# A change to a kernel

A Trainium2 kernel in raw Bass. Each change is traced through the code before it is run; then its result is given, and at the end why.

## The inputs

From the reference program:

~~~python
D_MODEL = 1024
BATCH = 1
SEQ = 1024
DEPTH = 1
DEC_BATCH = 1
DEC_SEQ = 512
PAST_LEN = 128
N_META = 16
GRID_W = 64
HEAD_DIM = 64
NA_HEADS = 8
NA_WIDTH = NA_HEADS * HEAD_DIM
NA_MAX_KH = 8
NA_KW = 16
DIFF_HEADS = 4
DIFF_WIDTH = DIFF_HEADS * 2 * HEAD_DIM
MIX_WIDTH = NA_WIDTH + DIFF_WIDTH
PROJ_WIDTH = 3 * NA_WIDTH + 3 * DIFF_WIDTH
Q_BLOCK = 128
ROPE_THETA = 10000.0
N_EXPERTS = 16
EC_CAPACITY_FACTOR = 2
D_FF_EXPERT = 2048
RMS_EPS = 1e-6
SUBLN_EPS = 1e-5
kernel_name = 'hymba_na_diffattn_ec_encoder'
_drawn_inputs = setup_inputs
def setup_inputs(seed: int = 0) -> dict:
    key = jax.random.key(seed)
    ks = jax.random.split(key, 20)
    f32 = jnp.float32
    nrm = lambda k, shape, s: jax.random.normal(k, shape, f32) * s
    return {
        'x_prompt': nrm(ks[0], (BATCH, SEQ, D_MODEL), 1.0),
        'x_sample': nrm(ks[1], (DEC_BATCH, DEC_SEQ, D_MODEL), 1.0),
        'meta_tokens': nrm(ks[2], (N_META, D_MODEL), 1.0),
        'norm_mix': 1.0 + nrm(ks[3], (DEPTH, D_MODEL), 0.01),
        'w_in': nrm(ks[4], (DEPTH, D_MODEL, PROJ_WIDTH), D_MODEL ** -0.5),
        'na_rpb': nrm(ks[5], (DEPTH, NA_HEADS, 2 * NA_MAX_KH - 1, 2 * NA_KW - 1), 0.02),
        'na_meta_bias': nrm(ks[6], (DEPTH, NA_HEADS, N_META), 0.02),
        'lambda_q1': nrm(ks[7], (DEPTH, HEAD_DIM), 0.1),
        'lambda_k1': nrm(ks[8], (DEPTH, HEAD_DIM), 0.1),
        'lambda_q2': nrm(ks[9], (DEPTH, HEAD_DIM), 0.1),
        'lambda_k2': nrm(ks[10], (DEPTH, HEAD_DIM), 0.1),
        'diff_subln': 1.0 + nrm(ks[11], (DEPTH, 2 * HEAD_DIM), 0.01),
        'w_out': nrm(ks[12], (DEPTH, MIX_WIDTH, D_MODEL), MIX_WIDTH ** -0.5),
        'norm_ffn': 1.0 + nrm(ks[13], (DEPTH, D_MODEL), 0.01),
        'w_router': nrm(ks[14], (DEPTH, D_MODEL, N_EXPERTS), D_MODEL ** -0.5),
        'w_gate': nrm(ks[15], (DEPTH, N_EXPERTS, D_MODEL, D_FF_EXPERT), D_MODEL ** -0.5),
        'w_up': nrm(ks[16], (DEPTH, N_EXPERTS, D_MODEL, D_FF_EXPERT), D_MODEL ** -0.5),
        'w_down': nrm(ks[17], (DEPTH, N_EXPERTS, D_FF_EXPERT, D_MODEL), D_FF_EXPERT ** -0.5),
        'final_norm': 1.0 + nrm(ks[18], (D_MODEL,), 0.01),
    }
def setup_inputs(seed=0):
    import zlib
    import numpy as np
    out = dict(_drawn_inputs(seed))
    spreads = {}
    factors = {'norm_mix': 4.65,
     'na_rpb': 8.0,
     'na_meta_bias': 8.0,
     'lambda_k1': 14.103,
     'lambda_q2': 5.126,
     'lambda_k2': 8.0,
     'diff_subln': 6.807,
     'norm_ffn': 4.663,
     'final_norm': 33.461,
     'lambda_q1': 4.076}
    for name, (base, spread) in spreads.items():
        noise = np.random.default_rng([zlib.crc32(name.encode()), seed]).standard_normal(out[name].shape)
        drawn = base * np.exp(spread * noise) if base else spread * noise
        out[name] = __import__('jax').numpy.asarray(drawn.astype(out[name].dtype))
    for name, factor in factors.items():
        out[name] = (out[name] * factor).astype(out[name].dtype)
    return out
~~~

## The kernel

This version passes the check below. Parts that the changes do not touch are left out, as marked.

~~~python
from contextlib import ExitStack
import numpy as np
import concourse.bass as bass
from concourse import mybir
f32 = mybir.dt.float32
f32r = mybir.dt.float32r
u32 = mybir.dt.uint32
ALU = mybir.AluOpType
ACT = mybir.ActivationFunctionType
AX = mybir.AxisListType
P = 128
D = 1024
KD = D // P
N_META = 16
# ... lines 15 to 17 left out
N_PROMPT, N_SAMPLE = 1024, 512
N_REAL = N_PROMPT + N_SAMPLE
FULL = N_REAL // P
TAIL = 2 * N_META
NTOK = N_REAL + TAIL
NT = FULL + 1
PT = N_PROMPT // P
NA_W = 512
PROJ = 3072
UNITS = 4
# ... lines 28 to 35 left out
RMS_EPS, SUB_EPS = 1e-6, 1e-5
LAMBDA_INIT = 0.2
# ... lines 38 to 45 left out
MIXR = 4
# ... lines 47 to 57 left out
CREDIT = 1
# ... lines 59 to 63 left out
def na_steps():
    out = []
    for ct, blocks in enumerate(((0,), (1, 2), (3,))):
        for block in blocks:
# ... lines 68 to 78 stand in the diff
    def enter(self, i, per):
        self.per, self.base, self.n = per, self.total + i * per, 0
    def leave(self, turns):
        assert self.n == self.per, (self.n, self.per)
        self.total += turns * self.per
        self.base, self.n = self.total, 0
# ... lines 85 to 90 left out
        self.total = self.base + self.n
        self.base, self.n = self.total, 0
def build(nc, x_all, w_in, w_out, w_router, w_gate, w_up, w_down, rpb, meta_bias, lambdas, vecs,
          final_norm, rope, ident_in, flip_in, pair_mask, y):
    acc_d = nc.dram_tensor("residual_rows", (NTOK, D), f32, kind="Internal").ap()
    mix_d = nc.dram_tensor("mixed_heads", (NTOK, D), f32, kind="Internal").ap()
# ... lines 97 to 103 left out
    with ctx:
# ... lines 105 to 107 left out
        def at(name, shape, off, dt=f32):
# ... lines 109 to 112 left out
        class Region:
            def __init__(self, off):
                self.off = off
            def __call__(self, name, shape, dt=f32):
                t = at(name, shape, self.off, dt)
                self.off += (int(np.prod(shape[1:])) * 4 + 31) // 32 * 32
                return t
        R = Region(start)
# ... lines 121 to 124 left out
        e_sq = at("e_sq", [P, 2, P], lam_off)
# ... lines 126 to 128 left out
        half_neg = R("half_neg", [P, 4])
# ... lines 130 to 143 left out
        ms_d = R("ms_d", [P, NT, UNITS])
        rstd_d = R("rstd_d", [P, NT, UNITS])
        const_end = R.off
        R = Region(const_end)
        hT_hi = R("hT_hi", [P, KD, NTOK], f32r)
        hT_lo = R("hT_lo", [P, KD, NTOK], f32r)
        after_h = R.off
# ... lines 151 to 154 left out
        after_w = R.off
# ... lines 156 to 158 left out
        late_off = R.off
        qTs += [R("qT1", [P, NTOK])]
        kTs += [R("kT1", [P, NTOK])]
        mix = R("mix", [P, MIXR, P])
# ... lines 163 to 180 left out
        R = Region(after_v0)
# ... lines 182 to 186 left out
        R = Region(after_v0)
# ... lines 188 to 190 left out
        R = Region(late_off)
        h_full = R("h_full", [P, 2, KD, P])
        assert R.off <= after_mix
        R = Region(cos_off)
        junk = R("junk", [P, 2, D])
        assert R.off <= after_sin
        R = Region(const_end)
        w_out_sb = R("w_out_sb", [P, KD, D])
        wo_hi = R("wo_hi", [P, KD, D], f32r)
        wo_lo = R("wo_lo", [P, KD, D], f32r)
        w_rt = R("w_rt", [P, KD, N_EXP])
# ... lines 202 to 214 stand in the diff
        lg_e = R("lg_e", [P, 2, N_EXP])
        lg_a = R("lg_a", [P, 2, N_EXP])
# ... lines 217 to 221 left out
        rivals = R("rivals", [N_EXP, 2, CAP_P])
        flip = R("flip", [HS, 2 * HS])
# ... lines 224 to 230 stand in the diff
        w_lo = R("w_lo", [P, NW, PIECE], f32r)
        xg = R("xg", [HS, 2, D])
# ... lines 233 to 241 left out
        R = Region(const_end)
# ... lines 243 to 263 left out
        mix_out = [sem(f"mix_out{b}") for b in range(MIXR)]
# ... lines 265 to 272 left out
        df_s, df_m, df_e, df_c = sem("df_s"), sem("df_m"), sem("df_e"), sem("df_c")
        df_t, df_et_a, df_et_d = sem("df_t"), sem("df_et_a"), sem("df_et_d")
        df_o, df_mix, df_sq = sem("df_o"), sem("df_mix"), sem("df_sq")
        wo_hi_done, wo_lo_done, mixT_hi_done = sem("wo_hi_done"), sem("wo_lo_done"), sem("mixT_hi_done")
        w_out_in, sub_ms, sub_rstd = sem("w_out_in"), sem("sub_ms"), sem("sub_rstd")
        mixs_in = [sem(f"mixs_in{b}") for b in range(2)]
        mixs_d, mT_ready, mT_evac = sem("mixs_d"), sem("mT_ready"), sem("mT_evac")
        xr_in = [sem(f"xr_in{b}") for b in range(2)]
        o_ready, x2_ready = sem("o_ready"), sem("x2_ready")
# ... lines 282 to 299 left out
        xf_in = [sem(f"xf_in{n}") for n in range(FULL // 2)]
# ... lines 301 to 312 left out
        def apart(eng):
            eng.sem_inc(passed[eng.engine], 1)
# ... lines 315 to 329 stand in the diff
            base = (4 * GRID_W, 0, N_PROMPT)[kind]
            rows = tile[f, base:base + KROWS[kind] * GRID_W].rearrange("p (r k) -> p r k", k=GRID_W)
# ... lines 332 to 351 left out
        def turned(row):
            return PT * 2 - 1 - row if row < PT * 2 else PT * 2 + FULL * 2 - 1 - row
        FILLS = [(h, n, min(P, np_ - n)) for h, np_ in ((full_h, 3 * QW * FROWS * WIN // 1024),
                                                        (band_h, 3 * QW * NA_HEADS * BROWS * WIN // 1024))
# ... lines 356 to 367 stand in the diff
        w_out_v = w_out.rearrange("(k p) n -> p k n", p=P)
        def bcast(handle, off, dims):
            row = int(np.prod(handle.shape[1:]))
            return bass.AP(tensor=handle, offset=off, ap=[[row, handle.shape[0]]] + dims)
        @block.sync
        def _(sp):
# ... lines 374 to 379 left out
            def load_x(t):
# ... lines 381 to 383 left out
                sp.dma_start(xt[0:rows, b, :], x_all[t * P:t * P + rows, :]).then_inc(x_in[b], 16)
# ... lines 385 to 474 left out
            def load_windows(u, block):
                sp.wait_ge(v_evac, 4 * (u + 1) + CREDIT)
                if u > 0:
                    sp.wait_ge(na_o, NS * (u - 1) + max(s for s, x in enumerate(NA) if x[2] == block) + 1)
                for r in range(4):
                    p0 = (r % 2) * GRID_W + WSTART[block]
                    at_p = WIN * (3 - r)
                    sp.dma_start(v_na[at_p:at_p + WIN, block::4, :],
                                 v0[p0:p0 + WIN, r // 2:FULL:2, :]).then_inc(vw_in[block], 16)
# ... lines 484 to 494 left out
            for u in range(UNITS):
                for s in range(NS + 2):
# ... lines 497 to 503 left out
                    for ct in range(3):
                        if s == first_of[ct + 1] and 3 * u + ct + 2 < 3 * UNITS:
                            sp.wait_ge(na_sb, 2 * (NS * u + s) + CREDIT)
                            load_bias(3 * u + ct + 2)
                    if s >= 2:
                        n = s - 2
                        ct, kind, block = NA[n]
                        g = na_store(u, n)
                        sp.wait_ge(na_mix, g + 1 + CREDIT)
                        if kind is None:
                            sp.dma_start(mix_d[N_REAL:NTOK, u * P:u * P + P], mix[0:TAIL, g % MIXR, :]).then_inc(mix_out[g % MIXR], 16)
                        else:
# ... lines 516 to 521 stand in the diff
                    sp.dma_start(w_out_sb[:, :, :], w_out_v).then_inc(w_out_in, 16)
                    sp.dma_start(w_rt[:, :, :], w_router).then_inc(w_out_in, 16)
                for s in range(DS + 3):
                    if u < UNITS - 1 and 0 <= s - 1 < ROPES:
# ... lines 526 to 556 stand in the diff
                    c_loads(T + 2)
                c_stores(T)
# ... lines 559 to 584 left out
        def _(act):
# ... lines 586 to 592 left out
            def squares(t):
# ... lines 594 to 597 left out
                act.activation(junk[0:rows, b, :], xt[0:rows, b, :], ACT.Square,
                               scale=D ** -0.5, accum_out=ms[0:rows, b, :]).then_inc(ss_ready, 1)
# ... lines 600 to 608 left out
            def evac(uu, n, bank):
                slot, c = chunk_of(uu, n)
# ... lines 611 to 657 left out
            for u in range(UNITS):
                for s in range(NS + 1):
# ... lines 660 to 667 left out
                    if s >= 1:
                        n = s - 1
                        ct, kind, block = NA[n]
                        act.wait_ge(na_t, u * NS + n + 1)
                        if n >= 1:
                            act.wait_ge(na_o, u * NS + n)
# ... lines 674 to 676 left out
                    if s < NS:
                        ct, kind, block = NA[s]
                        rows, w = (TAIL, 0) if kind is None else (P, KCOLS[kind])
                        for a in range(2):
                            act.wait_ge(na_sb, 2 * (u * NS + s) + a + 1 + CREDIT)
                            if s >= 4:
                                act.wait_ge(na_mix, u * NS + s - 3 + CREDIT)
                            act.activation(e_na[0:rows, exps(a, w)], e_na[0:rows, exps(a, w)], ACT.Exp,
                                           bias=nmax[0:rows, a, 0:1], scale=-1.0,
                                           accum_out=ssum[0:rows, s % 4, a:a + 1]).then_inc(na_e, 1)
# ... lines 687 to 690 left out
            for u in range(UNITS):
                last = u == UNITS - 1
                for s in range(DS + 3 + last):
                    if not last and 0 <= s - 1 < NCH:
                        evac(UNITS + u + 1, s - 1, 7)
                    if last and 4 <= s < 4 + KD:
                        split_wo(s - 4)
                    if u == 0 and s == 2:
                        split_wq(UNITS + 1, 2)
# ... lines 700 to 706 stand in the diff
                        for c in range(2):
                            act.wait_ge(df_m, 2 * (u * DS + s) + c + 1)
                            act.activation(e_df[0:rows, s % 2, c, 0:w], e_df[0:rows, s % 2, c, 0:w],
                                           ACT.Exp, bias=nmax[0:rows, s % 2, c:c + 1], scale=-1.0,
# ... lines 711 to 717 stand in the diff
                        copy(et_df[:, n % 2, 0:4 * P].rearrange("p (j r) -> p j r", r=P)[:, :, 0:rows],
# ... lines 719 to 729 stand in the diff
                b, rows = T % 2, c_rows(T)
                act.wait_ge(mT_ready, T + 1)
                if T >= 2:
                    act.wait_ge(o_ready, T - 1)
                for h in range(2):
                    k0 = h * KD // 2
                    src = ps[:, h * BANK:(h + 1) * BANK].rearrange("p (k r) -> p k r", r=P)
                    copy(mixT_hi[:, b, k0:k0 + KD // 2, 0:rows], src[:, :, 0:rows],
                         vec[:, 2 * KD + k0:2 * KD + k0 + 1]).then_inc(mixT_hi_done, 1)
            def softmax_rows(T):
                b, rows, row = T % 2, c_rows(T), c_tile(T) * P
                act.wait_ge(lg_max, T + 1)
                act.activation(lg_e[0:rows, b, :], ps[0:rows, 6 * BANK:6 * BANK + N_EXP], ACT.Exp,
                               bias=nmax[0:rows, b, 0:1], accum_out=ssum[0:rows, b, 0:1]).then_inc(lg_exp, 1)
# ... lines 744 to 746 left out
            def squares2(T):
                b, rows = T % 2, c_rows(T)
                act.wait_ge(x2_ready, T + 1)
                if T >= 2:
                    act.wait_ge(rstd2_ready, T - 1)
                act.activation(junk2[0:rows, b, :], x2[0:rows, b, :], ACT.Square,
                               scale=D ** -0.5, accum_out=ms2[0:rows, b, :]).then_inc(ss2_ready, 1)
# ... lines 754 to 823 left out
            act.wait_ge(o_ready, NT)
# ... lines 825 to 829 left out
            for n in range(PAIRS):
                act.wait_ge(xf_in[n], 16)
                for b in range(2):
                    act.wait_ge(rstd3, 2 * n + CREDIT)
                    act.activation(junk3[:, b, :], xf[:, 2 * n + b, :], ACT.Square,
                                   scale=D ** -0.5, accum_out=ms2[:, b, :]).then_inc(ss3, 1)
        @block.vector
        def _(dve):
# ... lines 838 to 842 left out
            dve.memset(half_neg[:, :], -0.5).then_inc(consts_dve, 1)
# ... lines 844 to 846 left out
            for n in range(2):
                dve.tensor_tensor_reduce(out=lam4[:, 2 * n, :], in0=lam4[:, 2 * n, :], in1=lam4[:, 2 * n + 1, :],
                                         scale=1.0, scalar=0.0, op0=ALU.mult, op1=ALU.add,
                                         accum_out=lam_s[:, n:n + 1]).then_inc(lam_dot, 1)
# ... lines 851 to 855 left out
            def a_norm(t):
# ... lines 857 to 860 left out
                dve.tensor_scalar(xn[0:rows, b, :], xt[0:rows, b, :], rstd[0:rows, b, :], None,
                                  ALU.mult).then_inc(xn_ready, 1)
            def a_scale(t):
# ... lines 864 to 868 left out
                dve.tensor_tensor(h_full[:, b, :, 0:rows], src[:, :, 0:rows],
                                  bcast(vec, 0, [[1, KD], [0, rows]]), ALU.mult).then_inc(h_scaled, 1)
# ... lines 871 to 893 left out
            def rotate(u, c):
# ... lines 895 to 915 left out
                dve.tensor_tensor(dst[:, c0:c1], dst[:, c0:c1], swp[:, 0:c1 - c0], ALU.add).then_inc(qk_rot, 1)
            def na_mix_part(u, n):
                rows = TAIL if NA[n][1] is None else P
                dve.wait_ge(na_e, 2 * (u * NS + n) + 2)
                own.mark(dve.reciprocal(rec[0:rows, n % 4, :], ssum[0:rows, n % 4, :]))
                dve.wait_ge(na_o, u * NS + n + 1)
                own.settle(dve)
                g = na_store(u, n)
                if g >= MIXR:
                    dve.wait_ge(mix_out[g % MIXR], 16 * (g // MIXR))
                dve.tensor_tensor(mix[0:rows, g % MIXR, :].rearrange("p (a d) -> p a d", a=2),
                                  ps[0:rows, 2 * BANK:2 * BANK + P].rearrange("p (a d) -> p a d", a=2),
                                  rec[0:rows, n % 4, :].rearrange("p (a o) -> p a o", o=1).to_broadcast([rows, 2, DH]),
                                  ALU.mult).then_inc(na_mix, 1)
# ... lines 930 to 944 left out
            for u in range(UNITS):
                if u > 0:
                    dve.wait_ge(na_o, NS * u)
                dve.wait_ge(v_evac, 4 * (u + 1) + CREDIT)
                dve.tensor_tensor(v_meta[:, :], v0[0:TAIL, FULL, :], pmask[:, :], ALU.mult).then_inc(vm_ready, 1)
                for s in range(NS + 2):
# ... lines 951 to 955 left out
                    if 0 <= s - 1 < NS:
# ... lines 957 to 959 left out
                        dve.wait_ge(na_t, u * NS + n + 1)
                        if n >= 1:
                            dve.wait_ge(na_o, u * NS + n)
# ... lines 963 to 966 left out
                    if s < NS:
# ... lines 968 to 970 left out
                        dve.wait_ge(na_s, u * NS + s + 1)
                        if s >= 1:
                            dve.wait_ge(na_e, 2 * (u * NS + s))
                        rows, w, k = (TAIL, 0, 0) if kind is None else (P, KCOLS[kind], kind)
                        apart(dve)
                        for a in range(2):
                            c0 = a * SLOT + BOFF[k] + (KCOLS[0] if kind is None and a == 0 else 0)
                            dve.tensor_tensor_reduce(
# ... lines 979 to 981 left out
                                accum_out=nmax[0:rows, a, 0:1]).then_inc(na_sb, 1)
# ... lines 983 to 989 left out
                        rotate(0, s - 2)
            def split_wo(k):
# ... lines 992 to 997 stand in the diff
                for t0, nt, rows in ((0, FULL, P), (FULL, 1, TAIL)):
                    src = ps[0:rows, 0:2 * BANK].rearrange("p (c n) -> p c n", c=2)
                    own.mark(dve.tensor_scalar(nsm[0:rows, :, t0 * N_META:(t0 + nt) * N_META],
                                               src[:, :, t0 * N_META:(t0 + nt) * N_META], -1.0, None, ALU.mult))
                own.settle(dve)
                dve.sem_inc(df_msn, 1)
                for t0, nt, rows in ((0, FULL, P), (FULL, 1, TAIL)):
                    for c in range(2):
                        own.mark(dve.tensor_reduce(nmm[0:rows, c, t0:t0 + nt],
                                                   nsm[0:rows, c, t0 * N_META:(t0 + nt) * N_META]
                                                   .rearrange("p (t m) -> p t m", m=N_META), AX.X, ALU.min))
                own.settle(dve)
                for s in range(DS + 3 + last):
                    if not last and 0 <= s - 10 < 4:
# ... lines 1012 to 1018 stand in the diff
                        own.mark(dve.reciprocal(rec[0:rows, n % 4, :], ssum[0:rows, n % 4, :]))
                        own.settle(dve)
                        own.mark(dve.tensor_scalar(sr[0:rows, b, :], rec[0:rows, n % 4, 1:2], ssum[0:rows, n % 4, 0:1],
                                                   neglam[0:rows, :], ALU.mult, ALU.mult))
                        own.settle(dve)
                        dve.scalar_tensor_tensor(out=e_df[0:rows, b, 0, 0:w], in0=e_df[0:rows, b, 1, 0:w],
                                                 scalar=sr[0:rows, b, :], in1=e_df[0:rows, b, 0, 0:w],
# ... lines 1026 to 1044 stand in the diff
                        dve.tensor_copy(e_df[0:rows, s % 2, :, kt * P:w], nsm[0:rows, :, t * N_META:(t + 1) * N_META])
                        for c in range(2):
                            dve.wait_ge(df_s, 2 * (u * DS + s) + c + 1)
                            dve.tensor_scalar(e_df[0:rows, s % 2, c, 0:kt * P],
                                              ps[0:rows, 2 * c * BANK:2 * c * BANK + kt * P], -1.0,
                                              nmm[0:rows, c, t:t + 1], ALU.mult, ALU.min,
# ... lines 1051 to 1057 stand in the diff
                        if kt > 4:
                            dve.tensor_copy(et_df[:, n % 2, 4 * P:8 * P].rearrange("p (j r) -> p j r", r=P)[:, :, 0:rows],
# ... lines 1060 to 1062 left out
                    if last and 5 <= s < 5 + KD:
                        split_wo(s - 5)
                    if u == 0 and s == 2:
                        split_wq(UNITS + 1, 2)
                    if u < UNITS - 2 and s in (5, 9, 13):
# ... lines 1068 to 1088 stand in the diff
                    dve.wait_ge(mixT_hi_done, 2 * T + h + 1)
                    k0 = h * KD // 2
                    src = ps[:, h * BANK:(h + 1) * BANK].rearrange("p (k r) -> p k r", r=P)
                    ks = slice(k0, k0 + KD // 2)
                    dve.scalar_tensor_tensor(out=mixT_lo[:, b, ks, 0:rows], in0=src[:, :, 0:rows],
                                             scalar=vec[:, 2 * KD + k0:2 * KD + k0 + 1],
                                             in1=mixT_hi[:, b, ks, 0:rows].bitcast(f32),
                                             op0=ALU.mult, op1=ALU.subtract).then_inc(mT_evac, 1)
            def residual(T):
                b, rows = T % 2, c_rows(T)
                dve.wait_ge(o_ready, T + 1)
                dve.wait_ge(xr_in[b], 8 * (T - b) + 16)
# ... lines 1101 to 1104 left out
                dve.tensor_tensor(x2[0:rows, b, :], ps[0:rows, off:off + D], xr[0:rows, b, :],
                                  ALU.add).then_inc(x2_ready, 1)
            def h2_columns(T):
# ... lines 1108 to 1110 left out
                dve.tensor_tensor(h2T[:, b, :, 0:rows], src[:, :, 0:rows],
                                  bcast(vec, KD, [[1, KD], [0, rows]]), ALU.mult).then_inc(h2_evac, 1)
            def softmax_rows(T):
# ... lines 1114 to 1120 left out
                dve.tensor_scalar(lg_a[0:rows, b, :], lg_e[0:rows, b, :], rec[0:rows, b, 0:1], None,
                                  ALU.mult).then_inc(lg_aff, 1)
# ... lines 1123 to 1129 left out
            def prompt_rows():
                dve.wait_ge(affT_evac, 1 + PT + CREDIT)
# ... lines 1132 to 1139 stand in the diff
            heads_scaled(2)
            for T in range(NT):
                h2_columns(T)
                if T + 2 < NT:
                    mix_lo(T + 2)
                softmax_rows(T)
                if T + 3 < NT:
# ... lines 1147 to 1155 left out
            dve.wait_ge(affT_evac, NT + CREDIT)
# ... lines 1157 to 1218 left out
            def xe_lo_part(turn):
                for k in range(KD):
                    dve.wait_ge(xe_hi_done, turn * KD + 2 * (k // 2) + 2)
                    off = (k // 2) * BANK + (k % 2) * SLOTS
                    dve.scalar_tensor_tensor(out=xe[:, k, 1, :], in0=ps[:, off:off + SLOTS],
                                             scalar=vec[:, KD + k:KD + k + 1], in1=xe[:, k, 0, :].bitcast(f32),
                                             op0=ALU.mult, op1=ALU.subtract).then_inc(xe_lo_done, 1)
            def result_rows(e, half):
# ... lines 1227 to 1229 left out
                dve.tensor_scalar(ye[:, 1, half * 512:(half + 1) * 512], ps[0:HS, 7 * BANK:8 * BANK],
                                  gate_cur[:, 1:2], None, ALU.mult).then_inc(ye_d, 1)
            def expert(e, last):
# ... lines 1233 to 1236 left out
                for m in range(NF):
# ... lines 1238 to 1240 left out
                    dve.tensor_tensor(gusum[:, m % 2, :, :], src[:, :, 0:SLOTS], part[:, m % 2, :, :],
                                      ALU.add).then_inc(sum_done, 1)
# ... lines 1243 to 1247 left out
                    dve.tensor_tensor(hf[:, m % 2, :], sil[:, m % 2, :], gusum[:, m % 2, 1, :],
                                      ALU.mult).then_inc(hf_done, 1)
                hidden_lo(e, NF - 1)
                split_lo(e, NF - 1 + LEAD - 1)
                for d in range(KD):
# ... lines 1253 to 1261 left out
                    dve.tensor_tensor(yT[:, d, :], ps[:, off:off + SLOTS], y_part[:, d % 2, :],
                                      ALU.add).then_inc(yT_done, 1)
# ... lines 1264 to 1273 left out
            with dve.Fori(0, PAIRS) as i:
                for b in range(2):
                    dve.wait_ge(rstd3, 2 * i + b + 1 + CREDIT)
                    dve.wait_ge(y_out[b], 16 * i + CREDIT)
                    dve.scalar_tensor_tensor(out=yo[:, b, :], in0=xf[:, bass.ds(2 * i + b, 1), :].rearrange("p o d -> p (o d)"),
                                             scalar=rstd[:, b, :], in1=g_fin[:, :], op0=ALU.mult,
                                             op1=ALU.mult).then_inc(y3, 1)
        @block.tensor
        def _(pe):
# ... lines 1283 to 1322 left out
            for n in range(NCH):
# ... lines 1324 to 1327 left out
                if n % 3 == 0:
                    pe.wait_ge(h_ready, min(n + 3, NT) if n < 9 else NT)
# ... lines 1330 to 1333 left out
            for u in range(UNITS):
                qT, kT = qTs[u % 2], kTs[u % 2]
                def scores(s):
                    ct, kind, block = NA[s]
                    pe.wait_ge(na_sb, 2 * (u * NS + s) + CREDIT)
# ... lines 1339 to 1357 left out
                def transposed(n):
                    ct, kind, block = NA[n]
                    pe.wait_ge(na_e, 2 * (u * NS + n) + 2)
                    mid = KCOLS[0] + N_META
                    both = slice(mid - N_META, mid + N_META)
                    if kind is None:
                        apart(pe)
                        pe.transpose(ps[0:2 * N_META, 3 * BANK:3 * BANK + TAIL], e_na[0:TAIL, both],
                                     ident[0:TAIL, 0:TAIL]).then_inc(na_t, 1)
# ... lines 1367 to 1374 left out
                def weighted(n):
# ... lines 1376 to 1380 left out
                    pe.wait_ge(na_et_d, u * NS + n + 1)
                    pe.wait_ge(na_mix, u * NS + n + CREDIT)
# ... lines 1383 to 1411 left out
                        v_rows(u + 1, s - v_at)
            for u in range(UNITS):
# ... lines 1414 to 1420 stand in the diff
                        if rows < P:
                            apart(pe)
# ... lines 1423 to 1425 left out
                        for j in range(kt // 4):
# ... lines 1427 to 1430 left out
                pe.wait_ge(df_m, 2 * DS * u)
                if u == 0:
                    pe.wait_ge(na_sb, 2 * NS * UNITS + CREDIT)
# ... lines 1434 to 1441 left out
                if u == 0:
                    pe.wait_ge(na_mix, NS * UNITS + CREDIT)
# ... lines 1444 to 1448 left out
                if not last:
                    project(UNITS + u + 1, 0, 1, 7, 1)
                for s in range(1, DS + 1 + last):
                    if s < DS:
                        scores(s)
                    if not last and s < NCH:
# ... lines 1455 to 1461 stand in the diff
                        pe.wait_ge(df_et_a, u * DS + n)
                        pe.wait_ge(df_et_d, u * DS + n + CREDIT)
                        if not last or n == 0:
                            pe.wait_ge(df_mix, u * DS + n + CREDIT)
                        if rows < P:
                            apart(pe)
                        for j in range(kt):
                            pe.transpose(ps[:, 4 * BANK + j * P:4 * BANK + j * P + rows],
                                         e_df[0:rows, b, 0, j * P:(j + 1) * P], ident[0:rows, 0:rows])
                        pe.transpose(ps[0:N_META, 6 * BANK:6 * BANK + rows],
                                     e_df[0:rows, b, 0, kt * P:kt * P + N_META], ident[0:rows, 0:rows]).then_inc(df_t, 1)
                    if not last and s < NCH:
# ... lines 1474 to 1480 stand in the diff
                        if last:
                            pe.wait_ge(df_mix, u * DS + n + CREDIT)
                        if rows < P:
                            apart(pe)
                        bank = 6 + last
                        o = ps[0:rows, bank * BANK + OCOL:bank * BANK + OCOL + P]
                        pe.matmul(o, et_df[0:N_META, b, 8 * P:8 * P + rows], v[0:N_META, FULL, :], start=True, stop=False)
                        for j in range(kt):
                            ins = pe.matmul(o, et_df[:, b, j * P:j * P + rows], v[:, k0 + j, :], start=False,
                                            stop=(j == kt - 1))
                        ins.then_inc(df_o, 1)
# ... lines 1492 to 1498 stand in the diff
                if T >= 1:
                    pe.wait_ge(mT_evac, 2 * T)
                if rows < P:
                    apart(pe)
                for k in range(KD):
                    ins = pe.transpose(ps[:, k * P:k * P + rows], mixs[0:rows, b, k * P:(k + 1) * P], ident[0:rows, 0:rows])
                ins.then_inc(mT_ready, 1)
            def project_out(T, n):
                b, rows = T % 2, c_rows(T)
                if n == 0:
                    pe.wait_ge(mT_evac, 2 * T + 2)
                    if T >= 2:
                        pe.wait_ge(x2_ready, T - 1)
                off = (2 + 2 * b + n) * BANK
                for k in range(KD):
                    for j, (x, w) in enumerate(((mixT_hi, wo_hi), (mixT_hi, wo_lo), (mixT_lo, wo_hi))):
                        ins = pe.matmul(ps[0:rows, off:off + 512], x[:, b, k, 0:rows], w[:, k, n * 512:(n + 1) * 512],
                                        start=(k == 0 and j == 0), stop=(k == KD - 1 and j == 2))
                if n == 1:
# ... lines 1518 to 1523 stand in the diff
                    apart(pe)
                for k in range(KD):
# ... lines 1526 to 1528 left out
            def logits(T):
                b, rows = T % 2, c_rows(T)
# ... lines 1531 to 1633 left out
        def _(pool):
            def rsqrt(out, in_, expo):
                return pool.tensor_tensor(out, in_, expo, ALU.pow)
# ... lines 1637 to 1639 left out
            def stats(i, bs, rows, ready, src, eps_in, done):
                for b in bs:
                    pool.wait_ge(ready, 2 * i + b + 1)
                    apart(pool)
                    pool.tensor_scalar(src[0:rows, b, :], src[0:rows, b, :], RMS_EPS, None, ALU.add).then_inc(eps_in, 1)
                    pool.wait_ge(eps_in, 2 * i + b + 1)
                    rsqrt(rstd[0:rows, b, :], src[0:rows, b, :], half_neg[0:rows, 0:1]).then_inc(done, 1)
# ... lines 1647 to 1655 stand in the diff
            for b in range(2):
                full = 16 * (PAIRS + (1 - b))
# ... lines 1658 to 1668 left out
            def scatter(e):
# ... lines 1670 to 1672 left out
                for hh, done in ((0, ye_a), (1, ye_d)):
                    pool.wait_ge(done, 2 * (e + 1) + 1)
                    apart(pool)
                    pool.indirect_dma_start(
                        out=acc_d, out_offset=bass.IndirectOffsetOnAxis(ap=idx_scatter[:, hh:hh + 1], axis=0),
                        in_=ye[:, hh, :], in_offset=None, compute_op=ALU.add).then_inc(scatter_out, 16)
# ... lines 1679 to 1731 left out
~~~

## The check

Each version is built for the chip and then run in the instruction-level simulator with its race detector on. The run must end, and the outputs must be finite and agree with the reference within bounds. A version can fail by a data race, a semaphore race, a deadlock, NaN or inf, wrong values, a read of memory that it has not written, or a refusal by the build. The simulator fills memory that was never written with NaN and refuses most reads of bytes that still belong to an earlier tile. The race detector takes semaphore waits and drains, with what follows from them, as order. Queue order serves between TensorE's matmuls and transposes, except in the row-tile case below; on another engine it does not order a compute instruction's write after an earlier compute instruction's read, whatever the distance. It also counts as data races, when nothing orders them, two engines on one PSUM bank and 32-partition quadrant, reads included; two matmuls from different row tiles of one tiling mode into one bank and quadrant; and two Pool instructions in which different Q7 cores both read or both write the same 16 partitions, the cores being counted from each operand's start partition. A wait on an engine's compute instruction covers its earlier compute instructions. Most reads of SBUF or PSUM bytes last written under another tensor's name are refused, padding included.

## Change 1, to the kernel above

~~~diff
--- before.py
+++ after.py
@@ -68,11 +68,11 @@
             for kind in range(3):
                 out.append((ct, kind, block))
     return out + [(None, None, None)]
-def diff_steps():
-    out = [(t, P, P, 0, PT) for t in range(PT)]
-    out += [(t, P, P, PT, FULL - PT) for t in range(PT, FULL)]
-    out += [(FULL, TAIL, TAIL, PT, FULL - PT), (FULL, TAIL, N_META, 0, PT)]
-    return out
+def diff_steps(last):
+    prompt = [(t, P, P, 0, PT) for t in range(PT)]
+    sample = [(t, P, P, PT, FULL - PT) for t in range(PT, FULL)]
+    tails = [(FULL, TAIL, TAIL, PT, FULL - PT), (FULL, TAIL, N_META, 0, PT)]
+    return tails + (prompt + sample if last else sample + prompt)
 class Chain:
     def __init__(self, sem):
         self.sem, self.base, self.n, self.total = sem, 0, 0, 0
@@ -202,13 +202,16 @@
         assert R.off <= after_h
         R = Region(after_w)
         mixs = R("mixs", [P, 2, D])
+        assert R.off <= late_off
+        R = Region(after_h)
         mixT_hi = R("mixT_hi", [P, 2, KD, P], f32r)
         mixT_lo = R("mixT_lo", [P, 2, KD, P], f32r)
         xr = R("xr", [P, 2, D])
+        assert R.off <= after_w
+        R = Region(late_off)
         x2 = R("x2", [P, 2, D])
         xn2 = R("xn2", [P, 2, D])
         h2T = R("h2T", [P, 2, KD, P])
-        R = Region(after_h)
         aff_all = R("aff_all", [N_EXP, NTOK])
         aff = R("aff", [LANES, N_SAMPLE + N_META])
         junk2 = R("junk2", [P, 2, D])
@@ -224,7 +227,6 @@
         rivalsT = R("rivalsT", [HS, 2, 2, N_EXP])
         wins = R("wins", [HS, 2, N_EXP])
         rowT = R("rowT", [HS, 2, N_EXP])
-        assert R.off <= after_w
         R = Region(const_end)
         raw = R("raw", [P, NRAW, PIECE])
         w_hi = R("w_hi", [P, NW, PIECE], f32r)
@@ -315,15 +317,19 @@
         CHUNKS = [(which, c) for which in range(3) for c in range(4)]
         NCH = len(CHUNKS)
         NA = na_steps()
-        DF = diff_steps()
-        NS, DS = len(NA), len(DF)
+        DFS = [diff_steps(u == UNITS - 1) for u in range(UNITS)]
+        NS, DS = len(NA), len(DFS[0])
         ITERS = 2 * UNITS
         OCOL = P
         ROPES = 8
         def na_store(u, n):
             return NT * u + n
-        def df_store(u, t):
-            return NT * UNITS + NT * u + t
+        def df_store(u, n):
+            return NT * UNITS + NT * u + max(n - 1, 0)
+        def stored_before(b, g):
+            return (g - b) // MIXR + 1
+        def last_store(T):
+            return df_store(UNITS - 1, [n for n, x in enumerate(DFS[-1]) if x[0] == c_tile(T)][-1])
         def first_token(kind, block):
             return (0, QR * GRID_W, N_PROMPT)[kind] + QW * block
         def window(tile, f, kind, block):
@@ -356,12 +362,10 @@
                  for n in range(0, np_, P)]
         DIAGS = 5
         first_of = [min(s for s, x in enumerate(NA) if x[0] == ct) for ct in range(3)] + [NS]
-        def stores(slot):
-            total = df_store(UNITS - 1, NT - 1) + 1
-            return (total - slot + MIXR - 1) // MIXR
         PAIRS = FULL // 2
         def c_tile(T):
             return FULL if T == 0 else T - 1
+        FIRST = 4
         def c_rows(T):
             return TAIL if T == 0 else P
         w_in_v = w_in.rearrange("(k p) n -> p k n", p=P)
@@ -516,6 +520,16 @@
                             dst = bass.AP(tensor=mix_d.tensor, offset=first_token(kind, block) * D + u * P,
                                           ap=[[GRID_W * D, QR], [D, QW], [1, P]])
                             sp.dma_start(dst, mix[:, g % MIXR, :]).then_inc(mix_out[g % MIXR], 16)
+            def c_loads(T):
+                b, rows, row = T % 2, c_rows(T), c_tile(T) * P
+                if T >= 2:
+                    sp.wait_ge(mT_ready, T - 1)
+                for slot in range(MIXR):
+                    sp.wait_ge(mix_out[slot], 16 * stored_before(slot, last_store(T)))
+                sp.dma_start(mixs[0:rows, b, :], mix_d[row:row + rows, :]).then_inc(mixs_in[b], 16)
+                if T >= 2:
+                    sp.wait_ge(x2_ready, T - 1)
+                sp.dma_start(xr[0:rows, b, :], x_all[row:row + rows, :]).then_inc(xr_in[b], 16)
             for u in range(UNITS):
                 if u == UNITS - 1:
                     sp.wait_ge(pj_ready, NCH * ITERS + CREDIT)
@@ -526,31 +540,21 @@
                         swap_halves(u + 1, s - 1)
                     if u < UNITS - 2 and s in (4, 8, 12):
                         load_w(UNITS + u + 2, s // 4 - 1)
-                    if 0 <= s - 2 < DS and s - 2 != FULL:
-                        t, rows = DF[s - 2][:2]
-                        g = df_store(u, t)
+                    if 1 <= s - 2 < DS:
+                        t, rows = DFS[u][s - 2][:2]
+                        g = df_store(u, s - 2)
                         sp.wait_ge(df_mix, DS * u + s - 1 + CREDIT)
                         col = u * P + NA_W
                         sp.dma_start(mix_d[t * P:t * P + rows, col:col + P], mix[0:rows, g % MIXR, :]).then_inc(mix_out[g % MIXR], 16)
-            def c_loads(T):
-                b, rows, row = T % 2, c_rows(T), c_tile(T) * P
-                if T >= 2:
-                    sp.wait_ge(mT_ready, T - 1)
-                sp.dma_start(mixs[0:rows, b, :], mix_d[row:row + rows, :]).then_inc(mixs_in[b], 16)
-                if T >= 2:
-                    sp.wait_ge(x2_ready, T - 1)
-                sp.dma_start(xr[0:rows, b, :], x_all[row:row + rows, :]).then_inc(xr_in[b], 16)
+                    if u == UNITS - 1 and s in (8, 9):
+                        c_loads(s - 8)
             def c_stores(T):
                 b, rows, row = T % 2, c_rows(T), c_tile(T) * P
                 sp.wait_ge(x2_ready, T + 1)
                 sp.dma_start(acc_d[row:row + rows, :], x2[0:rows, b, :]).then_inc(x2_out[b], 16)
                 sp.wait_ge(xn2_ready, T + 1)
                 sp.dma_start(h_d[row:row + rows, :], xn2[0:rows, b, :]).then_inc(xn2_out[b], 16)
-            for b in range(MIXR):
-                sp.wait_ge(mix_out[b], 16 * stores(b))
             sp.wait_ge(df_sq, DS * UNITS + CREDIT)
-            for T in range(2):
-                c_loads(T)
             sp.dma_start(flip[:, :], flip_in).then_inc(flip_rows, 16)
             for T in range(NT):
                 if T + 2 < NT:
@@ -700,7 +704,7 @@
                     if u < UNITS - 2 and s in (5, 9, 13):
                         split_wq(UNITS + u + 2, s // 4 - 1)
                     if s < DS:
-                        t, rows, keep, k0, kt = DF[s]
+                        t, rows, keep, k0, kt = DFS[u][s]
                         w = kt * P + N_META
                         if s >= 2:
                             act.wait_ge(df_t, u * DS + s - 1)
@@ -711,7 +715,7 @@
                                            accum_out=ssum[0:rows, s % 4, c:c + 1]).then_inc(df_e, 1)
                     if 0 <= s - 1 < DS:
                         n = s - 1
-                        t, rows, keep, k0, kt = DF[n]
+                        t, rows, keep, k0, kt = DFS[u][n]
                         act.wait_ge(df_t, u * DS + n + 1)
                         if n >= 2:
                             act.wait_ge(df_o, u * DS + n - 1)
@@ -719,11 +723,11 @@
                              ps[:, 4 * BANK:5 * BANK].rearrange("p (j r) -> p j r", r=P)[:, :, 0:rows]).then_inc(df_et_a, 1)
                     n = s - 3 - last
                     if 0 <= n < DS:
-                        t, rows, keep, k0, kt = DF[n]
+                        t, rows, keep, k0, kt = DFS[u][n]
                         act.wait_ge(df_mix, u * DS + n + 1 + CREDIT)
                         act.wait_ge(df_sq, u * DS + max(n - 1, 0) + CREDIT)
                         apart(act)
-                        act.activation(e_sq[0:keep, n % 2, :], mix[0:keep, df_store(u, t) % MIXR, :], ACT.Square,
+                        act.activation(e_sq[0:keep, n % 2, :], mix[0:keep, df_store(u, n) % MIXR, :], ACT.Square,
                                        accum_out=ms_d[0:keep, t, u:u + 1]).then_inc(df_sq, 1)
             act.wait_ge(df_sq, DS * UNITS + CREDIT)
             def mix_hi(T):
@@ -992,6 +996,18 @@
                 dve.wait_ge(wo_hi_done, k + 1)
                 dve.tensor_tensor(wo_lo[:, k, :], w_out_sb[:, k, :], wo_hi[:, k, :].bitcast(f32),
                                   ALU.subtract).then_inc(wo_lo_done, 1)
+            keep2 = (1.0 - LAMBDA_INIT) ** 2
+            def head_means(t0, t1):
+                return dve.tensor_scalar(ms_d[:, t0:t1, :], ms_d[:, t0:t1, :], 1.0 / (P * keep2), SUB_EPS / keep2,
+                                         ALU.mult, ALU.add)
+            def heads_scaled(T):
+                b, rows, t = T % 2, c_rows(T), c_tile(T)
+                dve.wait_ge(sub_rstd, 1 if T <= FIRST else 2)
+                dve.wait_ge(mixs_in[b], 8 * (T - b) + 16)
+                heads = mixs[0:rows, b, NA_W:D].rearrange("p (h f) -> p h f", f=P)
+                dve.tensor_tensor(heads, heads, rstd_d[0:rows, t:t + 1, :]
+                                  .rearrange("p o (h f) -> p (o h) f", f=1).to_broadcast([rows, UNITS, P]),
+                                  ALU.mult).then_inc(mixs_d, 1)
             for u in range(UNITS):
                 last = u == UNITS - 1
                 dve.wait_ge(df_ms, u + 1)
@@ -1012,7 +1028,7 @@
                         evac_v(UNITS + u + 1, s - 10)
                     if 0 <= s - 1 < DS:
                         n = s - 1
-                        t, rows, keep, k0, kt = DF[n]
+                        t, rows, keep, k0, kt = DFS[u][n]
                         w = kt * P + N_META
                         b = n % 2
                         dve.wait_ge(df_e, 2 * (u * DS + n) + 2)
@@ -1026,19 +1042,19 @@
                                                  op0=ALU.mult, op1=ALU.add).then_inc(df_c, 1)
                     n = s - 2 - last
                     if 0 <= n < DS:
-                        t, rows, keep, k0, kt = DF[n]
-                        g = df_store(u, t)
+                        t, rows, keep, k0, kt = DFS[u][n]
+                        g = df_store(u, n)
                         dve.wait_ge(df_o, u * DS + n + 1)
                         dve.wait_ge(mix_out[g % MIXR], 16 * (g // MIXR))
                         dve.wait_ge(df_sq, u * DS + max(n - 3, 0) + CREDIT)
-                        if n == DS - 1:
+                        if n == 1:
                             dve.wait_ge(df_sq, u * DS + n + CREDIT)
                         bank = 6 + last
                         dve.tensor_scalar(mix[0:keep, g % MIXR, :],
                                           ps[0:keep, bank * BANK + OCOL:bank * BANK + OCOL + P],
                                           rec[0:keep, n % 4, 0:1], None, ALU.mult).then_inc(df_mix, 1)
                     if s < DS:
-                        t, rows, keep, k0, kt = DF[s]
+                        t, rows, keep, k0, kt = DFS[u][s]
                         w = kt * P + N_META
                         if s >= 2:
                             dve.wait_ge(df_e, 2 * (u * DS + s - 1))
@@ -1051,7 +1067,7 @@
                                               accum_out=nmax[0:rows, s % 2, c:c + 1]).then_inc(df_m, 1)
                     if 0 <= s - 1 < DS:
                         n = s - 1
-                        t, rows, keep, k0, kt = DF[n]
+                        t, rows, keep, k0, kt = DFS[u][n]
                         dve.wait_ge(df_t, u * DS + n + 1)
                         if n >= 2:
                             dve.wait_ge(df_o, u * DS + n - 1)
@@ -1068,21 +1084,19 @@
                         split_wq(UNITS + u + 2, s // 4 - 1)
                     if not last and 0 <= s - 2 < ROPES:
                         rotate(u + 1, s - 2)
+                    if last and s == DS:
+                        dve.wait_ge(df_sq, u * DS + FIRST + 2 + CREDIT)
+                        head_means(0, FIRST)
+                        head_means(FULL, NT).then_inc(sub_ms, 1)
+                    if last and s == DS + 1:
+                        for T in range(2):
+                            heads_scaled(T)
             own.flat()
             dve.wait_ge(df_sq, DS * UNITS + CREDIT)
-            keep2 = (1.0 - LAMBDA_INIT) ** 2
-            dve.tensor_scalar(ms_d[:, :, :], ms_d[:, :, :], 1.0 / (P * keep2), SUB_EPS / keep2, ALU.mult, ALU.add).then_inc(sub_ms, 1)
+            head_means(FIRST, FULL).then_inc(sub_ms, 1)
             own.mark(dve.memset(aff[:, :], -1.0))
             own.settle(dve)
-            dve.wait_ge(sub_rstd, 1)
             own.flat()
-            def heads_scaled(T):
-                b, rows, t = T % 2, c_rows(T), c_tile(T)
-                dve.wait_ge(mixs_in[b], 8 * (T - b) + 16)
-                heads = mixs[0:rows, b, NA_W:D].rearrange("p (h f) -> p h f", f=P)
-                dve.tensor_tensor(heads, heads, rstd_d[0:rows, t:t + 1, :]
-                                  .rearrange("p o (h f) -> p (o h) f", f=1).to_broadcast([rows, UNITS, P]),
-                                  ALU.mult).then_inc(mixs_d, 1)
             def mix_lo(T):
                 b, rows = T % 2, c_rows(T)
                 for h in range(2):
@@ -1132,8 +1146,6 @@
                 own.mark(dve.tensor_copy(aff[0:N_EXP, 0:N_META], aff_all[:, N_REAL:N_REAL + N_META]))
                 own.mark(dve.tensor_copy(aff[0:N_EXP, N_META:PART], aff_all[:, 0:PART - N_META]))
                 own.mark(dve.tensor_copy(aff[32:32 + N_EXP, 0:PART], aff_all[:, PART - N_META:N_PROMPT]))
-            for T in range(2):
-                heads_scaled(T)
             for T in range(2):
                 mix_lo(T)
                 residual(T)
@@ -1414,7 +1426,7 @@
                 last = u == UNITS - 1
                 qT, kT = qTs[u % 2], kTs[u % 2]
                 def scores(s):
-                    t, rows, keep, k0, kt = DF[s]
+                    t, rows, keep, k0, kt = DFS[u][s]
                     for c in range(2):
                         if s >= 1:
                             pe.wait_ge(df_m, 2 * (u * DS + s - 1) + c + 1)
@@ -1455,7 +1467,7 @@
                         project(UNITS + u + 1, s, 0, 7, 1)
                     if s - 1 < DS:
                         n = s - 1
-                        t, rows, keep, k0, kt = DF[n]
+                        t, rows, keep, k0, kt = DFS[u][n]
                         b = n % 2
                         pe.wait_ge(v_evac, 4 * (u + UNITS + 1) + (0 if last else min(max(s - 9, 0), 4)) + CREDIT)
                         pe.wait_ge(df_c, u * DS + n + 1)
@@ -1474,7 +1486,7 @@
                         project(UNITS + u + 1, s, 1, 7, 1)
                     n = s - 1 - last
                     if 0 <= n < DS:
-                        t, rows, keep, k0, kt = DF[n]
+                        t, rows, keep, k0, kt = DFS[u][n]
                         b = n % 2
                         pe.wait_ge(df_et_a, u * DS + n + 1)
                         pe.wait_ge(df_et_d, u * DS + n + 1 + CREDIT)
@@ -1492,7 +1504,7 @@
                     if not last and 0 <= s - 9 < 4:
                         v_rows(UNITS + u + 1, s - 9)
             pe.wait_ge(wo_lo_done, KD)
-            pe.wait_ge(df_mix, DS * UNITS + CREDIT)
+            pe.wait_ge(df_m, 2 * DS * UNITS)
             def heads_to_columns(T):
                 b, rows = T % 2, c_rows(T)
                 pe.wait_ge(mixs_d, T + 1)
@@ -1518,6 +1530,8 @@
                     ins.then_inc(o_ready, 1)
             def h2_to_columns(T):
                 b, rows = T % 2, c_rows(T)
+                if T == 0:
+                    pe.wait_ge(df_mix, DS * UNITS + CREDIT)
                 pe.wait_ge(xn2_ready, T + 1)
                 pe.wait_ge(affT_evac, T + CREDIT)
                 if rows < P:
@@ -1647,9 +1661,15 @@
             with pool.Fori(0, PAIRS) as i:
                 stats(i, (0, 1), P, ss_ready, ms, ms_ready, rstd_ready)
             stats(PAIRS, (0,), TAIL, ss_ready, ms, ms_ready, rstd_ready)
+            def head_rstd(t0, t1):
+                n = (t1 - t0) * UNITS
+                return rsqrt(rstd_d[:, t0:t1, :].rearrange("p t u -> p (t u)"),
+                             ms_d[:, t0:t1, :].rearrange("p t u -> p (t u)"), bcast(half_neg, 0, [[0, n]]))
             pool.wait_ge(sub_ms, 1)
-            rsqrt(rstd_d[:, :, :].rearrange("p t u -> p (t u)"), ms_d[:, :, :].rearrange("p t u -> p (t u)"),
-                  bcast(half_neg, 0, [[0, NT * UNITS]])).then_inc(sub_rstd, 1)
+            head_rstd(FULL, NT)
+            head_rstd(0, FIRST).then_inc(sub_rstd, 1)
+            pool.wait_ge(sub_ms, 2)
+            head_rstd(FIRST, FULL).then_inc(sub_rstd, 1)
             for T in range(NT):
                 stats(T // 2, (T % 2,), c_rows(T), ss2_ready, ms2, ms2_ready, rstd2_ready)
             pool.wait_ge(idx_ready, 1)
~~~

### Trace

1. Hunks in order.
- `diff_steps(last)`: tails come first, then sample+prompt, or prompt+sample in the last unit. 14 steps, as before.
- Layout: `mixs` at `after_w`; `mixT_hi`, `mixT_lo`, `xr` at `after_h`; `x2`, `xn2`, `h2T`, `aff_all` through `rowT` at `late_off`; one assert dropped.
- `DFS`, `df_store(u, n)`, `stored_before`, `last_store`; `stores` removed; `FIRST = 4`.
- SP: `c_loads` waits on `mix_out` per tile; stores take steps 1 to 13; `c_loads(0)` and `c_loads(1)` go at s = 8, 9 of unit 3. The final wait on all `mix_out` is removed.
- ACT: `DFS[u]`, and the slot from `df_store(u, n)`.
- DVE: `head_means` in two parts, `heads_scaled(0..1)` at s = DS+1, same-slot wait at n == 1.
- PE: the end wait becomes `df_m`; `df_mix` moves to `h2_to_columns(0)`.
- Pool: three `head_rstd` in two stages.

2. Slots of `mix`. NT = 13, so `df_store(u, n)` is 52+13u+max(n-1,0). Steps 0 and 1 share g. Step 0 writes rows 0:32 and step 1 overwrites rows 0:16. Does step 1 overwrite before ACT squares step 0? `if n == 1: dve.wait_ge(df_sq, u * DS + n + CREDIT)` requires that one square. For n = 5, g is base+4, whose slot held steps 0 and 1; the wait on n-3 = 2 squares covers both. For n = 13, the former occupant is step 9, and 10 squares are required. Only n >= 1 is stored, so each g adds 16 once, and `16 * (g // MIXR)` counts the earlier stores of that slot. These slots are in order.

3. `ms_d` rows 0:16 of tile 12 are written by squares 0 and 1. Square 1 waits for `df_mix` of step 1, which came after square 0. That closes it.

4. Loads from `mix_d`. `last_store(0)` = 91, `last_store(1)` = 92, `last_store(12)` = 103. `stored_before(0, 91)` = 23, counting 0, 4, ..., 88; slot 3 gives 23, ending at 91. Every store to tile 12 has g <= 91 and every store to tile 0 has g <= 92, since NA and units 0 to 2 come earlier. One store per slot is in flight, because DVE refills a slot only after its previous store landed. The DRAM reads are ordered, and at s = 8 the stores waited for were issued at s <= 4, so SP does not block itself.

5. Early writes into `mixs` and `xr`. By SP's s = 8 in unit 3, `df_mix` of unit 3 step 6 has arrived. That puts unit 2's PE and DVE work behind it, and `pj_ready` at its full count was awaited. Lines 151 to 158, which name what lived there, are left out. The assert `R.off <= late_off` keeps `mixs` below `qT1` and `kT1`, which unit 3 uses.

6. `head_means` at s = 14. It waits for squares 0 to 5 of unit 3: tile 12 and tiles 0 to 3, exactly the two ranges scaled. ACT may still write tiles 4 to 11, which are other bytes. The second call's increment covers the first. Pool then fills `rstd_d` for tiles 12 and 0..3, giving `sub_rstd` = 1; T <= 4 maps to tiles 12 and 0..3. Tiles 4..11 need 2, after `sub_ms` = 2. All Pool operands start at partition 0, so cores do not cross. `heads_scaled(0)` at s = 15 waits on Pool and on loads already issued: no cycle.

7. PE and PSUM. `heads_to_columns` writes banks 0 and 1. Their DVE readers are the score reads, all covered by `df_m` >= 2*14*4. `project_out` writes banks 2 to 5; banks 4 and 5 were read by the `et_df` copies, awaited by PE's step 13. Bank 7 holds o in the last unit and is read by `df_mix` step 13; `h2_to_columns(0)` now waits for that. The lines naming its banks are left out, but nothing printed before it on PE touches bank 7.

8. Non-last units now run kt = 8 at n = 6..13, together with `v_rows` at s = 9..12. PE waits on `v_evac` before each transposition whatever kt is, and step n = s-1 has waited for its `et_df` copies before `v_rows`. Its bank is in unprinted lines; no conflict follows from the printed ones.

9. Moved buffers at `late_off`. From there the passing layout has `qT1` (1568*4 = 6272 bytes), `kT1` to 12544, then `mix` [P, 4, 128], 2048 bytes, at 12544..14592. The new layout has `x2` at 0..8192 and `xn2` at 8192..16384. `xn2[:, 1, :]` is 12288..16384 and covers all of `mix`. Formerly these tensors stood further on in the `after_w` region, behind the removed wait.

10. Who still reads `mix` when `xn2` for T = 1 is written? ACT's squares are finished before `mix_hi`. The SP stores, however, are DMAs whose source is `mix`: g = 100..103 belong to unit 3 steps 10 to 13, issued at s = 12..15. Their reading is known to be finished once `mix_out` reaches 26*16 per slot. Formerly `sp.wait_ge(mix_out[b], 16 * stores(b))` held back the first `c_loads`, and thus all of x2 and xn2.

11. Does another wait replace it? DVE's last waits for g = 100..103 ask 16*25, which is stores 96..99. `c_loads(1)` asks only through g = 92, `c_loads(2)` 93, `c_loads(3)` 94. Store 100 is first required by `c_loads(9)`, 103 by `c_loads(12)`. Up to its `x2`, the T = 1 row tile depends on `mixs_in`, `xr_in`, `mixs_d` and `o_ready`, all fed by loads issued at s = 8 and 9, before those stores. `sp.wait_ge(df_sq, ...)` shows that ACT read `mix`, not that the DMA did. The Trainium skill says that only the full semaphore increment shows a DMA finished, and that completion is not FIFO per issuing engine. The xn2 writer's own lines are left out and unchanged; while the removed wait stood they had no need to look at `mix_out`.

12. `x2` itself overlaps `qT1` and `kT1`, whose PE reads end before `df_m`. `aff` begins at 30848; its memset follows all squares, hence all o matmuls.

13. Forecast: the final stores out of `mix` and the write of `xn2[:, 1, :]` over the same SBUF bytes have no ordering wait. Forecast: the final stores out of `mix` and the write of `xn2[:, 1, :]` over the same SBUF bytes have no ordering wait on `mix_out`. No deadlock or unwritten read was found to come earlier.

Verdict before the run: it fails with a data race (chance of passing: 10 in 100).

### Result

The version deadlocked.

~~~text
DeadlockException: Deadlock detected!
simulate(): machine quiescent with 50 timeline(s) still parked — deadlock:
  core 0 I-16121: parked on SemWait { wait: SyncWait { sync_type: semaphore, id: 164, ant_name: Some("df_mix"), wait_mode: sem_ge_imm, wait_value: Some(3), wait_reg: None }, receive_overhead_ns: 29 }
  core 0 I-16139: 
~~~

## Trying a fix

The printed message says only that `df_mix` never reaches 3; the second line is cut. In unit 0 the third count comes from DVE's step 1; SP's store at s = 3 and PE's transpositions of step 2 ask it. DVE at s = 3 runs `if n == 1` before `df_m` of step 3, and waits for square 0. ACT reaches square 0 at s = 3 only after the exponentials of step 3, which need that `df_m`. Moving the same-slot wait from `DS - 1` to 1 closed this cycle; unit 3 repeats it at s = 4. Square 0 must precede those exponentials; moving DVE's step 1 back would still block PE. So the ACT block moves up. Trace steps 10 and 11 also leave stores 100 to 103 unawaited on `mix_out`, mended before DVE's T = 1.

~~~diff
--- before.py
+++ after.py
@@ -704,4 +704,12 @@
                     if u < UNITS - 2 and s in (5, 9, 13):
                         split_wq(UNITS + u + 2, s // 4 - 1)
+                    n = s - 3 - last
+                    if 0 <= n < DS:
+                        t, rows, keep, k0, kt = DFS[u][n]
+                        act.wait_ge(df_mix, u * DS + n + 1 + CREDIT)
+                        act.wait_ge(df_sq, u * DS + max(n - 1, 0) + CREDIT)
+                        apart(act)
+                        act.activation(e_sq[0:keep, n % 2, :], mix[0:keep, df_store(u, n) % MIXR, :], ACT.Square,
+                                       accum_out=ms_d[0:keep, t, u:u + 1]).then_inc(df_sq, 1)
                     if s < DS:
                         t, rows, keep, k0, kt = DFS[u][s]
@@ -722,12 +730,4 @@
                         copy(et_df[:, n % 2, 0:4 * P].rearrange("p (j r) -> p j r", r=P)[:, :, 0:rows],
                              ps[:, 4 * BANK:5 * BANK].rearrange("p (j r) -> p j r", r=P)[:, :, 0:rows]).then_inc(df_et_a, 1)
-                    n = s - 3 - last
-                    if 0 <= n < DS:
-                        t, rows, keep, k0, kt = DFS[u][n]
-                        act.wait_ge(df_mix, u * DS + n + 1 + CREDIT)
-                        act.wait_ge(df_sq, u * DS + max(n - 1, 0) + CREDIT)
-                        apart(act)
-                        act.activation(e_sq[0:keep, n % 2, :], mix[0:keep, df_store(u, n) % MIXR, :], ACT.Square,
-                                       accum_out=ms_d[0:keep, t, u:u + 1]).then_inc(df_sq, 1)
             act.wait_ge(df_sq, DS * UNITS + CREDIT)
             def mix_hi(T):
@@ -1148,4 +1148,7 @@
                 own.mark(dve.tensor_copy(aff[32:32 + N_EXP, 0:PART], aff_all[:, PART - N_META:N_PROMPT]))
             for T in range(2):
+                if T == 1:
+                    for slot in range(MIXR):
+                        dve.wait_ge(mix_out[slot], 16 * stored_before(slot, last_store(NT - 1)))
                 mix_lo(T)
                 residual(T)
~~~

Square 0 now needs only `df_mix` of step 0, which DVE gives one iteration earlier, so DVE's step 1 can proceed in every unit. The four new waits ask 26 stores per slot, all issued by SP at s = 15 or before, and `x2_ready` carries that order towards `xn2`. Remaining risk lies in left-out lines: other early writes over moved buffers, or bank 7 beside `v_rows`. These weigh considerably. Chance of passing: 66 in 100.

The patched version passed the check.

The run confirms that moving the squares ends the deadlock; that hunk cures the fault. The four waits on `mix_out` were not tested alone. No run reported a race, and whether the check needs them depends on the left-out writer of `xn2`. Apart from these four, no printed wait on `mix_out` orders stores 100 to 103 before the write of `xn2[:, 1, :]`. The four waits stand before `mix_lo(1)`, which does not write over `mix`, so they order more than that write alone would need. The patched version was not run on a chip.

## Why change 1 failed

An awaited instruction must not stand behind, on its own engine, a wait for something that the waiter issues later, or that depends on it through another engine. That follows from the Trainium skill, which calls the ScalarE and VectorE queues strict FIFO and lists unsatisfiable waits as a cause of hangs. Before the change the wait came at n = 13, when ACT had no exponentials left (`s < DS` false). A chip would hang too (not run).

The trace in hindsight. The gap is in step 2. It found rightly that the `n == 1` wait protects the slot, but never asked where ACT issues square 0 relative to DVE's place. Step 13 found no deadlock, and rested on no such trip; steps 4 and 6 tested liveness only for SP's early loads and the late `sub_rstd` chain.

Steps 10, 11 and 13 predicted a race between the last stores from `mix` and the write of `xn2[:, 1, :]`. The check of the failing version stopped at the deadlock and could not show it, and the patched version adds waits there, so its pass does not confirm it either. It rests on a guess that the left-out writer of `xn2`, and what leads to it, hold no wait that orders the stores.

To carry over. When a reordering moves a wait from a loop's last trip to an early one, run that trip on both engines: the awaited instruction must not stand behind a wait on something the waiter issues later, directly or through other engines, even where the wait rightly guards its buffer.
